# Two-layer transformer with three gated attention branches and convolutional gated feed-forward

A Trainium2 kernel in raw Bass, and a series of changes to it. Each change is traced through the code, then its result is given.

The kernel runs two layers over 512 tokens of width 1024, each with a mixer of 62 weight units followed by a gated feed-forward in two halves. Weights and activations are split into a high part by the Activation engine and a low part by the Vector engine, and the Tensor engine multiplies the parts into four rotating PSUM banks. The 64 attention steps are software-pipelined and spread over the mixer units by `N_STEPS` and `STEP0`, with `prob` buffers cycling through scores, softmax and transpose ahead of the product with V. Pool sums squares into `ssum`, from which the Tensor engine forms the mean square for each norm. Most cross-engine dependencies are semaphores wrapped in `Signal`, whose `at(layer, n)` gives the count that event n of a layer reaches.

## The inputs

The reference program's inputs, by name, type and shape:

~~~text
x: float32 [1, 512, 1024]
norm1_g: float32 [2, 1024]
w_in: float32 [2, 1024, 2308]
b_f: float32 [2, 4]
sinks: float32 [2, 8]
rel_bias: float32 [2, 4, 257]
w_gate: float32 [2, 1024, 3072]
b_gate: float32 [2, 3072]
w_br_a: float32 [2, 512, 1024]
w_br_b: float32 [2, 256, 1024]
w_br_c: float32 [2, 256, 1024]
w_out: float32 [2, 1024, 1024]
norm2_g: float32 [2, 1024]
w_up: float32 [2, 1024, 5632]
conv_w: float32 [2, 3, 5632]
conv_b: float32 [2, 5632]
w_down: float32 [2, 2816, 1024]
final_g: float32 [1024]
~~~

## The kernel

This version passes the check below. Parts that the changes do not touch are left out, as marked.

~~~python
from contextlib import ExitStack
import concourse.bass as bass
import numpy as np
from concourse import mybir
F32 = mybir.dt.float32
F32R = mybir.dt.float32r
ACT = mybir.ActivationFunctionType
ALU = mybir.AluOpType
P = 128
L = 2
S = 512
D = 1024
C = D // P
T = S // P
HD = 64
Q_SCALE = HD ** -0.5
EPS = 1e-6
A_PAIRS, B_PAIRS, C_PAIRS = 4, 2, 2
PAIRS = A_PAIRS + B_PAIRS + C_PAIRS
REL_CLIP = 128
EXT = P + S
D_FF = 2816
FF = D_FF // P
HALVES = (12, 10)
NEG = -1e30
LOWEST = -3e38
RAW = 4
SPL = 2
SLOT = 8 * P
WIN = [("win", i) for i in range(18)]
GATES = [u for b in range(3) for p in range(C // 2)
         for u in (("gate", b, 2 * p), ("gate", b, 2 * p + 1), ("proj", b, p))]
WOUT = [("wout", m) for m in range(C)]
MIX = WIN + GATES + WOUT
NMIX = len(MIX)
NUP = 2 * FF
NDOWN = 2 * 2 * C
UNITS = NMIX + NUP + NDOWN
PROJ_K = (A_PAIRS, B_PAIRS, C_PAIRS)
PROJ_K0 = (0, A_PAIRS, A_PAIRS + B_PAIRS)
Q_WIN = {0: 0, 1: 1, 2: 2, 3: 3, 6: 4, 7: 5, 12: 6, 13: 7}
K_WIN = {4: 0, 8: 1, 9: 2, 14: 3, 15: 4}
V_WIN = {5: 0, 10: 1, 11: 2, 16: 3, 17: 4}
ROPE = [0, 1, 2, 3, 4]
V_AT = {7: 0, 12: 1, 13: 2, 18: 3, 19: 4}
AUG_AT = 15
REL_AT = 14
F_AT = 2
STEPS = [(p, t, s) for p in range(PAIRS) for t in range(T) for s in range(2)]
NSTEP = len(STEPS)
TURN, PV = 3, 4
NPROB = TURN + 1
SPLIT_QK = [[("q", p, s, s) for s in range(2)] +
            [("k", max(0, p - 3), s, to) for s in range(2) for to in (s, 1 - s) if p == 0 or p >= A_PAIRS]
            for p in range(PAIRS)]
QK_AT = [sum(len(x) for x in SPLIT_QK[:p]) for p in range(PAIRS + 1)]
QK_UNIT = 6
FIRST_B = A_PAIRS * T * 2
FIRST_C = (A_PAIRS + B_PAIRS) * T * 2
def steps_per_unit():
    n = [0] * NMIX
    left = NSTEP + PV
    for u in range(NMIX):
        if u < 7:
            want = 0
        elif u < 18:
            want = 3
        elif u < 28:
            want = 2
        else:
            want = 1
        n[u] = min(want, left)
        left -= n[u]
    assert left == 0
    first = [sum(n[:u]) for u in range(NMIX)]
    return n, first
N_STEPS, STEP0 = steps_per_unit()
def groups_of_mixer():
# ... lines 79 to 91 left out
AHEAD, INSIDE, GMIX = groups_of_mixer()
NBANK = 4
assert GMIX % NBANK == 0 and NMIX % SPL == 0 and NUP % RAW == 0 and NDOWN % RAW == 0
def const_array():
    i, j = np.arange(P)[:, None], np.arange(2 * P)[None, :]
    chunk = S // 8
    parts = {}
    parts["ident"] = np.eye(P)
    parts["mean"] = np.full((P, P), 1.0 / D)
    age = (i // chunk + 2) - j // chunk
    parts["mask_a"] = np.where((age == 0) | (age == 1), 0.0, NEG)
    parts["mask_b"] = np.where(j[:, :P] // chunk <= i // chunk, 0.0, NEG)
    parts["mask_c"] = np.concatenate([np.zeros((P, S - P)), np.where(j[:, :P] <= i, 0.0, NEG)], 1)
    spread1 = np.zeros((P, 2))
    for f in range(4):
        for part in range(2):
            spread1[32 * f + 2 + part, 0] = spread1[32 * f + part, 1] = 1.0
    parts["spread1"] = spread1
    parts["minus"] = np.full((P, 1), -1.0)
    parts["eps"] = np.full((P, 1), EPS)
    return np.concatenate([parts[n] for n in CONST_AT], 1).astype(np.float32)
CONST_AT, CONST_COLS = {}, 0
for _name, _n in (("ident", P), ("mean", P), ("mask_a", 2 * P), ("mask_b", P), ("mask_c", S),
                  ("spread1", 2), ("minus", 1), ("eps", 1)):
    CONST_AT[_name] = (CONST_COLS, _n)
    CONST_COLS += _n
def spread_array():
    spread = np.zeros((4, 2, 2, P), np.float32)
    for f in range(4):
        for part in range(2):
            spread[f, 0, part, 32 * f + part] = 1.0
            spread[f, 1, part, 32 * f + 2 + part] = -1.0
    return spread.reshape(4, 4 * P)
def rotary_table():
    inv = np.float32(10000.0) ** (-np.arange(0, HD, 2, dtype=np.float32) / np.float32(HD))
    ang = np.arange(S, dtype=np.float32)[None, :] * inv.astype(np.float32)[:, None]
    rows = np.tile(ang, (P // (HD // 2), 1)).astype(np.float64)
    return np.stack([np.cos(rows), np.sin(rows)], 1).astype(np.float32)
def qk_items(i):
    p, j = i // (2 * T) + 1, i % (2 * T)
    return SPLIT_QK[p][j:j + 1] if p < PAIRS else []
def width(step):
    p, t, _ = STEPS[step]
    if p < A_PAIRS:
        return min(t + 1, 2) * P
    return (t + 1) * P
def unit_cols(u):
    return PROJ_K[u[1]] * 2 * P if u[0] == "proj" else SLOT
def raw_slot(n):
    return n % RAW if n < NMIX else (n - NMIX) % RAW
# ... lines 142 to 146 left out
RAW_PER_LAYER = [sum(raw_dmas(n) for n in range(UNITS) if raw_slot(n) == s) for s in range(RAW)]
RAW_AT_FFN = [sum(raw_dmas(n) for n in range(NMIX) if raw_slot(n) == s) for s in range(RAW)]
class Signal:
    def __init__(self, sem, per_layer, head=0):
        self.sem, self.per_layer, self.head = sem, per_layer, head
    def at(self, layer, n):
        return layer * self.per_layer + (n + 1 + self.head)
def build(nc, A):
    with ExitStack() as ctx:
        def sb(name, shape, dt=F32):
            return ctx.enter_context(nc.sbuf_tensor(name, shape, dt))
        def ps(name):
            return ctx.enter_context(nc.psum_tensor(name, [P, S], F32))
        def sem(name):
            return ctx.enter_context(nc.semaphore(name))
        def signal(name, per_layer, head=0):
            return Signal(sem(name), per_layer, head)
# ... lines 164 to 180 left out
        consts = sb("consts", [P, CONST_COLS])
        def const(name):
            at, n = CONST_AT[name]
            return consts[:, at:at + n]
# ... lines 185 to 201 left out
        rel_ext = nc.dram_tensor("rel_ext", [L * 4, P, EXT], F32, kind="Internal").ap()
# ... lines 203 to 214 left out
        MERGED_AT = [0, 1, 2, 3, 4, 5, 8, 9]
        def k_st(kc, s):
            return act2[:, PAIRS + 2 * (kc % 2) + s]
        HP = S + 2
# ... lines 219 to 275 left out
        rel_m = signal("rel_m", 4)
        scores = signal("scores", NSTEP, 1)
        s_max = signal("s_max", NSTEP, 2)
        s_neg = signal("s_neg", NSTEP, 1)
        s_exp = signal("s_exp", NSTEP)
        s_tot = signal("s_tot", FIRST_B)
        s_rcp = signal("s_rcp", NSTEP)
        s_norm = signal("s_norm", NSTEP)
        turned = signal("turned", NSTEP, NPROB)
        p_t = signal("p_t", NSTEP, 1)
        pv = signal("pv", NSTEP, 2)
        y_hi = signal("y_hi", PAIRS)
        y_lo = signal("y_lo", PAIRS, 1)
        gate_x = signal("gate_x", 3 * C)
        gate_t = signal("gate_t", 3 * C, 1)
# ... lines 291 to 294 left out
        hp = signal("hp", 2 * FF)
        pad0 = signal("pad0", 1)
        tap2 = signal("tap2", 2 * FF)
        tap1 = signal("tap1", 2 * FF)
# ... lines 299 to 310 left out
        dsl = bass.ds
        past_wait = {e: sem(f"past_wait_{e}") for e in ("sp", "dve", "pool")}
        def wait_alone(eng, name, sem_, value):
            eng.wait_ge(sem_, value)
            eng.sem_inc(past_wait[name], 1)
        def gain(row, m):
            return gains[:, dsl(row * C + m, 1)]
        def cpar(l, chunk, what):
            return conv[:, dsl(l * (2 * FF * 4) + chunk * 4 + what, 1)]
# ... lines 320 to 323 left out
        def raw_value_ffn(l, f, s):
            return 16 * RAW_PER_LAYER[s] * l + (16 * (RAW_AT_FFN[s] + 1) + 4 * (f - s))
# ... lines 326 to 343 left out
        def down_order(half):
            u = 0
            for m4 in range(0, C, 4):
                for part in range(2):
                    for m in range(m4, m4 + 4):
                        yield u, m, part
                        u += 1
# ... lines 351 to 367 left out
            def slot(s, lo, hi, ncol, cols):
                return raw[lo:hi, s, 0:cols].rearrange("p (c n) -> p c n", n=ncol)
            def one(ap):
                return ap.rearrange("l p c n -> p (l c) n")
# ... lines 372 to 458 left out
        def _(pe):
# ... lines 460 to 466 left out
            for c in range(C):
                if c % 2 == 0:
                    pe.wait_ge(x_in_s[c // 2], 16)
                if c >= 4:
                    pe.wait_ge(h_new.sem, c - 3)
                for t in range(T):
                    last = nc.tensor.transpose(bank[c % 4][:, t * P:(t + 1) * P], x_in[:, t, c * P:(c + 1) * P],
                                               ident[:, :])
                last.then_inc(x_turned, 1)
            pe.wait_ge(const_in, 48)
            def split_mm(out, col, s, xhi, xlo, start, stop, m=P):
                a, b = whi[:, s, col:col + m], wlo[:, s, col:col + m]
                mm(out, a, xhi, start=start, stop=False)
                mm(out, a, xlo, start=False, stop=False)
                return mm(out, b, xhi, start=False, stop=stop)
            def bank_free(l, g):
                if g < NBANK:
                    pe.wait_ge(h_new.sem, h_new.at(l, g - NBANK))
                else:
                    sig, e = freed[g - NBANK]
                    pe.wait_ge(sig.sem, sig.at(l, e))
            def mean_squares(l, e):
                pe.wait_ge(ssum_done.sem, ssum_done.at(l, e * C - 1))
                mm(bank_t[:, :], mean, ssum[:, :], start=True, stop=True).then_inc(ms.sem, 1)
            def step_scores(l, i):
                p, t, s = STEPS[i]
# ... lines 493 to 511 left out
            def step_turn(l, i):
                pe.wait_ge(s_norm.sem, s_norm.at(l, i))
                pe.wait_ge(p_t.sem, p_t.at(l, i - 1))
                if i == 0:
                    pe.wait_ge(v_done.sem, v_done.at(l, 0))
                for j in range(width(i) // P):
                    last = nc.tensor.transpose(bank_t[:, j * P:(j + 1) * P], prob[i % NPROB][:, j * P:(j + 1) * P],
                                               ident[:, :])
                last.then_inc(turned.sem, 1)
            def step_pv(l, i):
                p, t, s = STEPS[i]
                pe.wait_ge(p_t.sem, p_t.at(l, i))
                if (t, s) == (0, 0):
                    pe.wait_ge(y_lo.sem, y_lo.at(l, p - 1))
                vc = 0 if p < A_PAIRS else p - 3
                if (t, s) == (0, 0):
                    pe.wait_ge(v_done.sem, v_done.at(l, vc))
                nk = width(i) // P
                for j in range(nk):
                    last = mm(bank_y[s * HD:(s + 1) * HD, t * P:(t + 1) * P],
                              v[:, vc, t + 1 - nk + j, s * HD:(s + 1) * HD],
                              probT[i % 2][:, j * P:(j + 1) * P], start=j == 0, stop=j == nk - 1)
                last.then_inc(pv.sem, 1)
            def attention_step(l, i):
                if i < NSTEP:
                    step_scores(l, i)
                if TURN <= i < NSTEP + TURN:
                    step_turn(l, i - TURN)
                if PV <= i:
                    step_pv(l, i - PV)
# ... lines 542 to 546 left out
            def ahead(l, n):
                if n == F_AT:
                    pe.wait_ge(wf_lo_s.sem, wf_lo_s.at(l, 0))
                    pe.wait_ge(rms.sem, rms.at(l, 0))
                    for c in range(C):
                        mm(bank_t[0:4, :], wf_hi[:, c, :], hg[:, 0, c, :], start=c == 0, stop=False)
# ... lines 553 to 555 left out
                if V_AT.get(n) == 0:
                    pe.wait_ge(f_x.sem, f_x.at(l, 0))
                    turn_v(l, 0, bank_t).then_inc(v_turn.sem, 1)
                for kind, c, g in AHEAD[n]:
                    bank_free(l, g)
# ... lines 561 to 563 left out
                    else:
                        pe.wait_ge(spread_r, 1)
                        pe.wait_ge(f_lo.sem, f_lo.at(l, 0))
                        mm(bank[g % 4][:, :], spread[:, c, 0, :], f_part[0], start=True, stop=False)
                        mm(bank[g % 4][:, :], spread[:, c, 1, :], f_part[1], start=False, stop=True).then_inc(group.sem, 1)
            def mixer_tiles(u):
                if u[0] in ("win", "gate"):
# ... lines 571 to 577 left out
            def mixer_unit(l, n):
# ... lines 579 to 583 left out
                for i, (gi, col, xhi, xlo, start, stop) in enumerate(tiles):
# ... lines 585 to 593 left out
                    if stop:
                        last.then_inc(used.sem if i == len(tiles) - 1 else group.sem, 1)
                    while done < steps and (i + 1) * (steps + 1) >= (done + 1) * len(tiles) and i < len(tiles) - 1:
                        attention_step(l, STEP0[n] + done)
                        done += 1
                assert done == steps
            def up_unit(l, s, bank_wait, b, first=False):
                sig, e = bank_wait
                pe.wait_ge(sig.sem, sig.at(l, e))
                for c in range(C):
                    if first:
                        pe.wait_ge(hg_lo.sem, hg_lo.at(l, c))
                    last = split_mm(bank[b][:, :], c * P, s, hg[:, 0, c, :], hg[:, 1, c, :], c == 0, c == C - 1)
                last.then_inc(used.sem, 1)
            def up_pair(l, half, j, jj, first):
                f = UP0[half] + 2 * j
                for i in range(2):
                    pe.wait_ge(w_lo.sem, w_lo.at(l, NMIX + f + i))
                    lead = first and half == 0
                    if not isinstance(j, int) or j >= 2:
                        before = (hp, 2 * (PAIR0[half] + j) + i - NBANK)
                    else:
                        before = (h_mid if half else h_new, C - NBANK + 2 * j + i)
                    up_unit(l, i, before, 2 * jj + i, first=lead and i == 0)
                    if lead and i == 0:
                        mean_squares(l, 1)
            def down(l, half):
                nk = HALVES[half] // 2
                for u, m, part in down_order(half):
                    f = DOWN0[half] + u
                    pe.wait_ge(w_lo.sem, w_lo.at(l, NMIX + f))
                    if part == 0 and m < NBANK:
                        pe.wait_ge(hp.sem, hp.at(l, 2 * (PAIR0[half] + HALVES[half]) - NBANK + m))
                    elif part == 0:
                        done = (h_mid.sem, h_mid.at(l, m - NBANK)) if half == 0 else (h_new.sem, h_new.at(l, C + m - NBANK))
                        pe.wait_ge(*done)
                    for c in range(nk):
                        ch = part * nk + c
                        if m == 0:
                            pe.wait_ge(glu_lo.sem, glu_lo.at(l, PAIR0[half] + ch))
                        last = split_mm(bank[m % 4][:, :], c * P, f % SPL, act2[:, ch, 0, :], act2[:, ch, 1, :],
                                        part == 0 and c == 0, part == 1 and c == nk - 1)
                    last.then_inc(used.sem, 1)
# ... lines 637 to 664 left out
        def _(act):
# ... lines 666 to 668 left out
            def split_hi(l, n, s, r, arrived, cols):
                act.wait_ge(raw_in[r], arrived)
                act.wait_ge(used.sem, used.at(l, n - SPL))
                fn(whi[:, s, 0:cols], raw[:, r, 0:cols], ACT.Copy).then_inc(w_hi.sem, 1)
            def split_hi_mixer(l, n):
                split_hi(l, n, n % SPL, raw_slot(n), raw_value(l, n), unit_cols(MIX[n]))
            def split_hi_ffn(l, f, r, cols):
                split_hi(l, NMIX + f, r % SPL, r, raw_value_ffn(l, f, r), cols)
            def gained_hi(m, row, ready):
                act.wait_ge(h_new.sem, ready)
                fn(hg[:, 0, m, :], h[:, m, :], ACT.Copy, scale=gain(row, m)).then_inc(hg_hi.sem, 1)
            def square(m, ready, free_sq):
                act.wait_ge(h_new.sem, ready)
                if free_sq is not None:
                    act.wait_ge(ssum_done.sem, free_sq)
                fn(sq[m % 2][:, :], h[:, m, :], ACT.Square).then_inc(sq_done.sem, 1)
            def norm_chunk(l, e, m):
                row, ready = 2 * l + 1 + e, h_new.at(l, e * C + m)
# ... lines 687 to 690 left out
                if m == C - 1:
                    gained_hi(m, row, ready)
            def root(l, e):
                act.wait_ge(ms.sem, ms.at(l, e))
                fn(rt[:, :], bank_t[:, :], ACT.Sqrt, bias=eps).then_inc(rms.sem, 1)
            act.dma_start(ident, A["consts"][:, 0:P]).then_inc(ident_in, 16)
            act.dma_start(gains[:, :], A["gains"]).then_inc(gains_in, 16)
            act.dma_start(relr, A["rel_rev"]).then_inc(rel_in, 16)
            act.dma_start(consts[:, P:], A["consts"][:, P:]).then_inc(const_in, 16)
            act.dma_start(conv[:, :], A["conv"]).then_inc(const_in, 16)
            act.dma_start(spread_in, A["spread"]).then_inc(const_in, 16)
            act.wait_ge(gains_in, 16)
            for c in range(C):
                gained_hi(c, 0, c + 1)
                square(c, c + 1, c - 1 if c >= 2 else None)
                if c == 1:
                    split_hi(0, 0, 0, 0, 16, SLOT)
            act.wait_ge(const_in, 48)
            fn(spread[:, :, :, :].rearrange("p c i n -> p (c i n)"), spread_in, ACT.Copy).then_inc(spread_r, 1)
            def forget_abs(l):
                act.wait_ge(small_in, 16 * l + 16)
                act.wait_ge(f_x.sem, f_x.at(l, 0))
                fn(f_aux[0:4, :], f_lin[0:4, :], ACT.Abs, bias=small[0:4, 3 * C + 8:3 * C + 9]).then_inc(f_abs.sem, 1)
            def forget_exp(l):
                act.wait_ge(f_abs.sem, f_abs.at(l, 0))
                fn(f_aux[0:4, :], f_aux[0:4, :], ACT.Exp, scale=-1.0).then_inc(f_exp.sem, 1)
            def forget_log(l):
                act.wait_ge(f_exp.sem, f_exp.at(l, 0))
                fn(f_aux[0:4, :], f_aux[0:4, :], ACT.Ln, bias=1.0).then_inc(f_log.sem, 1)
            def forget_hi(l):
                act.wait_ge(f_sum.sem, f_sum.at(l, 0))
                fn(f_part[0], f_cum[0:4, :], ACT.Copy).then_inc(f_hi.sem, 1)
            def split_qk_hi(l, item):
                kind, c, s, to = item
# ... lines 725 to 727 left out
                if kind == "q":
                    fn(q_st[c][r, s, :], q[r, c, :], ACT.Copy).then_inc(qk_hi.sem, 1)
                else:
                    fn(k_st(c, s)[to * HD:(to + 1) * HD, 0, :], k[r, c, :], ACT.Copy).then_inc(qk_hi.sem, 1)
            def step_exp(l, i):
                p, _, s = STEPS[i]
# ... lines 734 to 740 left out
            def step_copy(l, i):
                w = width(i)
                act.wait_ge(turned.sem, turned.at(l, i))
                act.wait_ge(pv.sem, pv.at(l, i - 2))
                fn(probT[i % 2][:, 0:w], bank_t[:, 0:w], ACT.Copy).then_inc(p_t.sem, 1)
            def branch_hi(l, p):
                act.wait_ge(pv.sem, pv.at(l, 8 * p + 7))
                fn(act2[:, p, 0, :], bank_y[:, :], ACT.Copy).then_inc(y_hi.sem, 1)
            def attention_step(l, i):
                if TURN <= i < NSTEP + TURN:
                    step_copy(l, i - TURN)
                if PV <= i and (i - PV) % 8 == 7:
                    branch_hi(l, (i - PV) // 8)
                if i < NSTEP:
                    step_exp(l, i)
                for item in qk_items(i):
                    split_qk_hi(l, item)
# ... lines 758 to 767 left out
            def merged_hi(l, m):
                act.wait_ge(summed.sem, summed.at(l, 2 * C + m))
                fn(act2[:, MERGED_AT[m], 0, :], acc[m], ACT.Copy, scale=0.5).then_inc(m_hi.sem, 1)
            def after(l, n):
                u = MIX[n]
                if u[0] == "win" and u[1] in ROPE:
                    rotate(l, n)
                if u[0] == "gate":
                    e = u[1] * C + u[2]
                    if e == 0:
                        act.wait_ge(half_b.sem, half_b.at(l, 0))
                    act.wait_ge(gate_x.sem, gate_x.at(l, e))
                    t = tmp[u[2] % 2]
                    fn(t[:, :], t[:, :], ACT.Tanh, scale=0.5, bias=gate_b[:, e:e + 1]).then_inc(gate_t.sem, 1)
                if u[0] == "proj" and u[1] == 2:
                    for m in (2 * u[2], 2 * u[2] + 1):
                        merged_hi(l, m)
                if u[0] == "wout":
                    m = u[1]
                    norm_chunk(l, 0, m)
            def conv_tap2(l, i, jj, pair):
                act.wait_ge(hp.sem, hp.at(l, 2 * pair + i))
                act.wait_ge(glu_lo.sem, glu_lo.at(l, pair - 2))
                fn(cv[i][jj], hpad[i][jj][:, 2:HP], ACT.Identity, scale=cpar(l, i * FF + pair, 2),
                   bias=cpar(l, i * FF + pair, 3)).then_inc(tap2.sem, 1)
            def up_pair(l, half, j, jj, before):
                f, pair = UP0[half] + 2 * j, PAIR0[half] + j
                if not (half == 0 and isinstance(j, int) and j == 0):
                    split_hi_ffn(l, f, 2 * jj, SLOT)
                if half == 0 and isinstance(j, int) and j == 1:
                    root(l, 1)
                if before:
                    conv_tap2(l, 0, 1 - jj, pair - 1)
                split_hi_ffn(l, f + 1, 2 * jj + 1, SLOT)
                if before:
                    gated(l, half, j - 1, 1 - jj)
            def gated(l, half, j, jj):
                pair = PAIR0[half] + j
                conv_tap2(l, 1, jj, pair)
                act.wait_ge(tap0.sem, tap0.at(l, 2 * pair))
                fn(th[jj], cv[0][jj], ACT.Tanh, scale=0.5).then_inc(tanh.sem, 1)
                act.wait_ge(glu.sem, glu.at(l, pair))
                fn(act2[:, dsl(j, 1), 0, :].rearrange("p c s -> p (c s)"), th[jj], ACT.Copy).then_inc(glu_hi.sem, 1)
            with act.Fori(0, L) as l:
                for n in range(NMIX):
# ... lines 813 to 816 left out
                    if n == 0:
                        act.wait_ge(wf_in, 16 * l + 16)
                        fn(wf_hi[:, :, :], wf[:, :, :], ACT.Copy).then_inc(wf_hi_s.sem, 1)
                        root(l, 0)
                    if n > 0:
# ... lines 822 to 830 left out
                    if n == QK_UNIT:
                        for item in SPLIT_QK[0]:
                            split_qk_hi(l, item)
                    for i in range(N_STEPS[n]):
                        attention_step(l, STEP0[n] + i)
                after(l, NMIX - 1)
                for half in range(2):
                    last = HALVES[half] - 1
                    up_pair(l, half, 0, 0, False)
                    up_pair(l, half, 1, 1, True)
                    with act.Fori(1, HALVES[half] // 2) as it:
                        for jj in range(2):
                            up_pair(l, half, it * 2 + jj, jj, True)
                    cols = HALVES[half] // 2 * P
                    done = [None, None]
                    for u, m, part in down_order(half):
                        f = DOWN0[half] + u
# ... lines 848 to 859 left out
            act.wait_ge(ms.sem, ms.at(L, 0))
            fn(stat[:, 0, :], bank_t[:, 0:T], ACT.Sqrt, bias=eps).then_inc(rms.sem, 1)
            act.wait_ge(rrms_fin, 1)
            for i in range(1, 2 * T, 2):
                act.wait_ge(t_fin, i + 1)
                fn(out_st[:, i // 2, S:2 * S], bank[i % 4][:, :], ACT.Copy, scale=stat[:, 1, i // 2:i // 2 + 1]).then_inc(o_fin_a, 1)
        @block.vector
        def _(dve):
# ... lines 868 to 900 left out
            def split_lo_ffn(l, f, r, cols):
                split_lo(l, NMIX + f, r % SPL, r, cols)
            def norm_lo(l, e, m, row):
                dve.wait_ge(hg_hi.sem, hg_hi.at(l, e))
                ve.scalar_tensor_tensor(out=hg[:, 1, m, :], in0=h[:, m, :], scalar=gain(row, m), in1=hi_f[:, m, :],
                                        op0=ALU.mult, op1=ALU.subtract).then_inc(hg_lo.sem, 1)
            def scale_tables(l):
                dve.wait_ge(rt_done.sem, rt_done.at(l, 0))
                dve.wait_ge(tab_in, 16 * l + 16)
                for i in range(2):
                    ve.tensor_tensor(tab[:, i, :], tab[:, i, :], rt[:, :], ALU.mult).then_inc(tab_r.sem, 1)
                dve.wait_ge(tab_r.sem, tab_r.at(l, 1))
            def forget_x(l):
                dve.wait_ge(f_ps.sem, f_ps.at(l, 0))
                ve.tensor_tensor(f_lin[0:4, :], bank_t[0:4, :], rt[0:4, :], ALU.mult).then_inc(f_x.sem, 1)
            def forget_sum(l):
                dve.wait_ge(f_abs.sem, f_abs.at(l, 0))
# ... lines 918 to 931 left out
            def split_qk_lo(l, n, item):
                kind, c, s, to = item
                r = slice(s * HD, (s + 1) * HD)
                dve.wait_ge(qk_hi.sem, qk_hi.at(l, n))
                if kind == "q":
                    other = slice((1 - s) * HD, (2 - s) * HD)
                    ve.tensor_tensor(q_st[c][other, s, :], q[r, c, :], q_st[c][r, s, :].bitcast(F32),
                                     ALU.subtract).then_inc(qk_lo.sem, 1)
                else:
                    ve.tensor_tensor(k_st(c, s)[to * HD:(to + 1) * HD, 1, :], k[r, c, :],
                                     k_st(c, s)[r, 0, :].bitcast(F32), ALU.subtract).then_inc(qk_lo.sem, 1)
            def step_max(l, i):
                p, t, s = STEPS[i]
                w, r = width(i), i % 4
                if i == FIRST_B:
                    dve.wait_ge(rel_m.sem, rel_m.at(l, 3))
                if p < A_PAIRS:
                    bias = mask_a[:, 2 * P - w:2 * P]
                elif p < A_PAIRS + B_PAIRS:
                    bias = rel[:, 2 * (p - A_PAIRS) + s, S - w:S]
                else:
                    bias = mask_c[:, S - w:S]
                dve.wait_ge(scores.sem, scores.at(l, i))
                wait_alone(dve, "dve", turned.sem, turned.at(l, i - NPROB))
                ve.tensor_tensor_reduce(out=prob[i % NPROB][:, 0:w], in0=bank_s[i % 2][:, 0:w], in1=bias, scale=1.0,
                                        scalar=LOWEST, op0=ALU.add, op1=ALU.max,
                                        accum_out=mx[:, r:r + 1]).then_inc(s_max.sem, 1)
                dve.wait_ge(s_max.sem, s_max.at(l, i))
                if p < A_PAIRS:
                    head = p + A_PAIRS * s
                    if i == 0:
                        dve.wait_ge(small_in, 16 * l + 16)
                    ve.tensor_scalar(nmx[:, r:r + 1], mx[:, r:r + 1], small[:, 3 * C + head:3 * C + head + 1], -1.0,
                                     ALU.max, ALU.mult).then_inc(s_neg.sem, 1)
                else:
                    ve.tensor_scalar(nmx[:, r:r + 1], mx[:, r:r + 1], -1.0, None, ALU.mult).then_inc(s_neg.sem, 1)
            def step_norm(l, i):
                p, _, _ = STEPS[i]
                w, r = width(i), i % 4
                dve.wait_ge(s_exp.sem, s_exp.at(l, i))
                if p < A_PAIRS:
                    ve.tensor_tensor(sums[:, r:r + 1], sums[:, r:r + 1], sink_e[:, r:r + 1], ALU.add).then_inc(s_tot.sem, 1)
                    dve.wait_ge(s_tot.sem, s_tot.at(l, i))
                ve.reciprocal(rsum[:, r:r + 1], sums[:, r:r + 1]).then_inc(s_rcp.sem, 1)
                dve.wait_ge(s_rcp.sem, s_rcp.at(l, i))
                ve.tensor_scalar(prob[i % NPROB][:, 0:w], prob[i % NPROB][:, 0:w], rsum[:, r:r + 1], None,
                                 ALU.mult).then_inc(s_norm.sem, 1)
            def branch_lo(l, p):
                dve.wait_ge(y_hi.sem, y_hi.at(l, p))
                ve.tensor_tensor(act2[:, p, 1, :], bank_y[:, :], act2[:, p, 0, :].bitcast(F32),
                                 ALU.subtract).then_inc(y_lo.sem, 1)
            def attention_step(l, i):
                if i < NSTEP:
                    step_max(l, i)
                if PV <= i and (i - PV) % 8 == 7:
                    branch_lo(l, (i - PV) // 8)
                if 1 <= i < NSTEP + 1:
                    step_norm(l, i - 1)
                for item in qk_items(i - 1):
                    p = (i - 1) // (2 * T) + 1
                    split_qk_lo(l, QK_AT[p] + SPLIT_QK[p].index(item), item)
            def ahead(l, n):
                if n == F_AT:
                    forget_x(l)
                if V_AT.get(n) == 0:
                    dve.wait_ge(v_turn.sem, v_turn.at(l, 0))
                    ve.tensor_copy(v[:, 0].rearrange("p t d -> p (t d)"), bank_t[:, :]).then_inc(v_done.sem, 1)
                for kind, c, g in AHEAD[n]:
                    if kind == "v":
# ... lines 1001 to 1006 left out
            def after(l, n):
                u, g = MIX[n], INSIDE[n][0]
                b = bank[g % 4]
                if u[0] == "wout" and u[1] > 0:
                    norm_lo(l, u[1] - 1, u[1] - 1, 2 * l + 1)
                if u[0] != "proj":
                    dve.wait_ge(used.sem, used.at(l, n))
                if u[0] == "win":
                    i = u[1]
                    if i in ROPE:
                        scale = Q_SCALE if i in Q_WIN else 1.0
                        dst = q[:, Q_WIN[i], :] if i in Q_WIN else k[:, K_WIN[i], :]
                        dve.wait_ge(rotated.sem, rotated.at(l, i))
                        ve.scalar_tensor_tensor(out=dst, in0=b[:, :], scalar=scale, in1=tab[:, 0, :],
                                                op0=ALU.mult, op1=ALU.mult).then_inc(rope_cos.sem, 1)
                        ve.tensor_tensor(rot[:, :], rot[:, :], tab[:, 1, :], ALU.mult).then_inc(rope_sin.sem, 1)
                        dve.wait_ge(rope_cos.sem, rope_cos.at(l, i))
                        dve.wait_ge(rope_sin.sem, rope_sin.at(l, i))
                        ve.tensor_tensor(dst, dst, rot[:, :], ALU.add).then_inc(qkv.sem, 1)
                    elif i in Q_WIN:
                        ve.scalar_tensor_tensor(out=q[:, Q_WIN[i], :], in0=b[:, :], scalar=Q_SCALE, in1=rt[:, :],
                                                op0=ALU.mult, op1=ALU.mult).then_inc(qkv.sem, 1)
                    elif i in K_WIN:
                        ve.tensor_tensor(k[:, K_WIN[i], :], b[:, :], rt[:, :], ALU.mult).then_inc(qkv.sem, 1)
                    else:
                        dve.wait_ge(v_turn.sem, v_turn.at(l, V_WIN[i] - 1))
                        ve.tensor_tensor(vt[:, :], b[:, :], rt[:, :], ALU.mult).then_inc(qkv.sem, 1)
                elif u[0] == "gate":
                    ve.tensor_tensor(tmp[u[2] % 2][:, :], b[:, :], rt[:, :], ALU.mult).then_inc(gate_x.sem, 1)
                elif u[0] == "proj":
                    for i in range(2):
                        m = 2 * u[2] + i
                        e = u[1] * C + m
                        bi = bank[INSIDE[n][i] % 4]
                        t = tmp[m % 2]
                        if i == 0:
                            dve.wait_ge(group.sem, group.at(l, 2 + e // 2))
                        else:
                            dve.wait_ge(used.sem, used.at(l, n))
                        dve.wait_ge(gate_t.sem, gate_t.at(l, e))
                        if u[1] == 0:
                            ve.scalar_tensor_tensor(out=acc[m], in0=t[:, :], scalar=1.0, in1=bi[:, :],
                                                    op0=ALU.add, op1=ALU.mult).then_inc(summed.sem, 1)
                        else:
                            ve.scalar_tensor_tensor(out=t[:, :], in0=t[:, :], scalar=1.0, in1=bi[:, :],
                                                    op0=ALU.add, op1=ALU.mult).then_inc(prod.sem, 1)
                            dve.wait_ge(prod.sem, prod.at(l, e - C))
                            ve.tensor_tensor(acc[m], acc[m], t[:, :], ALU.add).then_inc(summed.sem, 1)
                    if u[1] == 2:
                        for m in (2 * u[2], 2 * u[2] + 1):
                            dve.wait_ge(m_hi.sem, m_hi.at(l, m))
                            ve.scalar_tensor_tensor(out=act2[:, MERGED_AT[m], 1, :], in0=acc[m], scalar=0.5,
                                                    in1=act2[:, MERGED_AT[m], 0, :].bitcast(F32),
                                                    op0=ALU.mult, op1=ALU.subtract).then_inc(m_lo.sem, 1)
                else:
                    m = u[1]
                    ve.tensor_tensor(h[:, m, :], h[:, m, :], b[:, :], ALU.add).then_inc(h_new.sem, 1)
                    if m == C - 1:
                        norm_lo(l, m, m, 2 * l + 1)
            def hp_evac(l, half, i, j, jj):
                dve.wait_ge(used.sem, used.at(l, NMIX + UP0[half] + 2 * j + i))
                ve.tensor_tensor(hpad[i][jj][:, 2:HP], bank[2 * jj + i][:, :], rt[:, :], ALU.mult).then_inc(hp.sem, 1)
            def taps(l, half, i, j, jj):
                pair = PAIR0[half] + j
# ... lines 1071 to 1077 left out
            def gated(l, half, j, jj):
                pair = PAIR0[half] + j
                taps(l, half, 1, j, jj)
                dve.wait_ge(tanh.sem, tanh.at(l, pair))
                ve.scalar_tensor_tensor(out=th[jj], in0=th[jj], scalar=1.0, in1=cv[0][jj],
                                        op0=ALU.add, op1=ALU.mult).then_inc(silu.sem, 1)
                dve.wait_ge(silu.sem, silu.at(l, pair))
                dve.wait_ge(tap0.sem, tap0.at(l, 2 * pair + 1))
                ve.scalar_tensor_tensor(out=th[jj], in0=th[jj], scalar=0.5, in1=cv[1][jj],
                                        op0=ALU.mult, op1=ALU.mult).then_inc(glu.sem, 1)
            def gated_lo(l, half, j, jj):
                pair = PAIR0[half] + j
                dve.wait_ge(glu_hi.sem, glu_hi.at(l, pair))
                to = act2[:, dsl(j, 1), :, :].rearrange("p c i s -> p (c i) s")
                ve.tensor_tensor(to[:, 1, :], th[jj], to[:, 0, :].bitcast(F32), ALU.subtract).then_inc(glu_lo.sem, 1)
            def down_evac(l, half, u, m):
                if half == 1 and m > 0:
                    norm_lo(l, C + m - 1, m - 1, 2 * l + 2)
                dve.wait_ge(used.sem, used.at(l, NMIX + DOWN0[half] + u))
                ve.tensor_tensor(h[:, m, :], h[:, m, :], bank[m % NBANK][:, :],
                                 ALU.add).then_inc(h_new.sem if half else h_mid.sem, 1)
            def up_pair(l, half, j, jj, before, before2):
                f = UP0[half] + 2 * j
                if not (half == 0 and isinstance(j, int) and j == 0):
                    split_lo_ffn(l, f, 2 * jj, SLOT)
                if before2:
                    gated_lo(l, half, j - 2, jj)
                elif before and half == 0:
                    ve.memset(pads[:, :, 0:2], 0.0).then_inc(pad0.sem, 1)
                    dve.wait_ge(pad0.sem, pad0.at(l, 0))
                    dve.wait_ge(rt_done.sem, rt_done.at(l, 1))
                    hp_evac(l, half, 0, 0, 0)
                if before:
                    taps(l, half, 0, j - 1, 1 - jj)
                    hp_evac(l, half, 1, j - 1, 1 - jj)
                elif half == 1:
                    down_evac(l, 0, 2 * C - 1, C - 1)
                split_lo_ffn(l, f + 1, 2 * jj + 1, SLOT)
                if before:
                    gated(l, half, j - 1, 1 - jj)
                if before or half == 1:
                    hp_evac(l, half, 0, j, jj)
            def halve_gate_bias(l):
                dve.wait_ge(small_in, 16 * l + 16)
                ve.tensor_scalar(gate_b[:, :], small[:, 0:3 * C], 0.5, None, ALU.mult).then_inc(half_b.sem, 1)
            dve.wait_ge(const_in, 48)
            with dve.Fori(0, L) as l:
                for n in range(NMIX):
                    if n + 1 < NMIX:
                        split_lo_mixer(l, n + 1)
                    else:
                        split_lo_ffn(l, 0, 0, SLOT)
                    if n == 0:
                        dve.wait_ge(wf_hi_s.sem, wf_hi_s.at(l, 0))
                        ve.tensor_tensor(wf_lo[:, :, :], wf[:, :, :], wf_hi[:, :, :].bitcast(F32),
                                         ALU.subtract).then_inc(wf_lo_s.sem, 1)
                        continue
                    if n == 1:
                        scale_tables(l)
                    if n == F_AT + 3:
                        forget_sum(l)
                    if n == F_AT + 4:
                        forget_lo(l)
# ... lines 1141 to 1181 left out
            for c in range(C):
                dve.wait_ge(sq_done.sem, sq_done.at(L, c - C))
                ve.tensor_scalar(h[:, c, :], h[:, c, :], gain(2 * L, c), None, ALU.mult).then_inc(y_fin, 1)
            dve.wait_ge(rms.sem, rms.at(L, 0))
            ve.reciprocal(stat[:, 1, :], stat[:, 0, :]).then_inc(rrms_fin, 1)
            dve.wait_ge(rrms_fin, 1)
            for i in range(0, 2 * T, 2):
# ... lines 1189 to 1192 left out
        def _(pool):
            def add_square(m, ready, own):
                if m == 0:
                    wait_alone(pool, "pool", sq_done.sem, ready)
                    nc.gpsimd.tensor_copy(ssum[:, :], sq[0][:, :]).then_inc(ssum_done.sem, 1)
                else:
                    pool.wait_ge(sq_done.sem, ready)
                    pool.wait_ge(ssum_done.sem, own)
                    nc.gpsimd.tensor_tensor(ssum[:, :], ssum[:, :], sq[m % 2][:, :], ALU.add).then_inc(ssum_done.sem, 1)
            for m in range(C):
                add_square(m, m + 1, m)
            pool.wait_ge(ext_ready, 1)
            copies = ext[:, 0:EXT].rearrange("h (o s) -> h o s", o=1).to_broadcast([L * 4, P, EXT])
            pool.dma_start(rel_ext[:, :, :], copies).then_inc(rel_out, 16)
            with pool.Fori(0, L) as l:
                for e in range(2):
                    wait_alone(pool, "pool", rms.sem, rms.at(l, e))
                    nc.gpsimd.tensor_tensor(rt[:, :], rt[:, :], const("minus").to_broadcast([P, S]), ALU.pow).then_inc(rt_done.sem, 1)
                    for m in range(C):
                        add_square(m, sq_done.at(l, e * C + m), ssum_done.at(l, e * C + m - 1))
def kernel(**inputs):
    import concourse.bacc as bacc
    from concourse.bass_utils import run_bass_kernel_spmd
    a = {name: np.ascontiguousarray(x) for name, x in inputs.items()}
    def chunks(x):
        x = x.reshape(*x.shape[:-1], -1, P)
        return np.moveaxis(x, -1, 0)
    norms = np.stack([a["norm1_g"], a["norm2_g"]], 1).reshape(2 * L, D)
    small = np.zeros((L, P, 3 * C + 9), np.float32)
    small[:, :, 0:3 * C] = np.moveaxis(chunks(a["b_gate"]), 0, 1)
    small[:, :, 3 * C:3 * C + 8] = a["sinks"][:, None, :]
    small[:, 0:4, 3 * C + 8] = a["b_f"]
# ... lines 1225 to 1237 left out
    for name, x in arrays.items():
        arrays[name] = np.ascontiguousarray(x)
        aps[name] = nc.dram_tensor(f"in_{name}", x.shape, F32, kind="ExternalInput").ap()
    aps["out"] = nc.dram_tensor("out_0", (1, S, D), F32, kind="ExternalOutput").ap()
# ... lines 1242 to 1245 left out
~~~

## The check

Each version is built for the chip and then run in the instruction-level simulator with its race detector on. The run must end, and the outputs must be finite and agree with the reference within bounds. A version can fail by a data race (a PSUM bank conflict among them), a semaphore race, a deadlock, NaN or inf, wrong values, a read of memory that it has not written, or a refusal by the build. The simulator fills memory that was never written with NaN and refuses most reads of bytes that still belong to an earlier tile.

## Change 1, to the kernel above

This one passes the check and is taken as given; some later changes start from it.

~~~diff
--- before.py
+++ after.py
@@ -107,12 +107,11 @@
         for part in range(2):
             spread1[32 * f + 2 + part, 0] = spread1[32 * f + part, 1] = 1.0
     parts["spread1"] = spread1
-    parts["minus"] = np.full((P, 1), -1.0)
     parts["eps"] = np.full((P, 1), EPS)
     return np.concatenate([parts[n] for n in CONST_AT], 1).astype(np.float32)
 CONST_AT, CONST_COLS = {}, 0
 for _name, _n in (("ident", P), ("mean", P), ("mask_a", 2 * P), ("mask_b", P), ("mask_c", S),
-                  ("spread1", 2), ("minus", 1), ("eps", 1)):
+                  ("spread1", 2), ("eps", 1)):
     CONST_AT[_name] = (CONST_COLS, _n)
     CONST_COLS += _n
 def spread_array():
@@ -128,8 +127,8 @@
     rows = np.tile(ang, (P // (HD // 2), 1)).astype(np.float64)
     return np.stack([np.cos(rows), np.sin(rows)], 1).astype(np.float32)
 def qk_items(i):
-    p, j = i // (2 * T) + 1, i % (2 * T)
-    return SPLIT_QK[p][j:j + 1] if p < PAIRS else []
+    p, j = i // (2 * T) + 1, i % (2 * T) - 1
+    return SPLIT_QK[p][j:j + 1] if p < PAIRS and j >= 0 else []
 def width(step):
     p, t, _ = STEPS[step]
     if p < A_PAIRS:
@@ -904,6 +903,9 @@
                 dve.wait_ge(hg_hi.sem, hg_hi.at(l, e))
                 ve.scalar_tensor_tensor(out=hg[:, 1, m, :], in0=h[:, m, :], scalar=gain(row, m), in1=hi_f[:, m, :],
                                         op0=ALU.mult, op1=ALU.subtract).then_inc(hg_lo.sem, 1)
+            def reciprocal_rms(l, e):
+                dve.wait_ge(rms.sem, rms.at(l, e))
+                ve.reciprocal(rt[:, :], rt[:, :]).then_inc(rt_done.sem, 1)
             def scale_tables(l):
                 dve.wait_ge(rt_done.sem, rt_done.at(l, 0))
                 dve.wait_ge(tab_in, 16 * l + 16)
@@ -983,10 +985,10 @@
             def attention_step(l, i):
                 if i < NSTEP:
                     step_max(l, i)
+                if 1 <= i < NSTEP + 1:
+                    step_norm(l, i - 1)
                 if PV <= i and (i - PV) % 8 == 7:
                     branch_lo(l, (i - PV) // 8)
-                if 1 <= i < NSTEP + 1:
-                    step_norm(l, i - 1)
                 for item in qk_items(i - 1):
                     p = (i - 1) // (2 * T) + 1
                     split_qk_lo(l, QK_AT[p] + SPLIT_QK[p].index(item), item)
@@ -1103,6 +1105,7 @@
                 if before2:
                     gated_lo(l, half, j - 2, jj)
                 elif before and half == 0:
+                    reciprocal_rms(l, 1)
                     ve.memset(pads[:, :, 0:2], 0.0).then_inc(pad0.sem, 1)
                     dve.wait_ge(pad0.sem, pad0.at(l, 0))
                     dve.wait_ge(rt_done.sem, rt_done.at(l, 1))
@@ -1131,6 +1134,7 @@
                         dve.wait_ge(wf_hi_s.sem, wf_hi_s.at(l, 0))
                         ve.tensor_tensor(wf_lo[:, :, :], wf[:, :, :], wf_hi[:, :, :].bitcast(F32),
                                          ALU.subtract).then_inc(wf_lo_s.sem, 1)
+                        reciprocal_rms(l, 0)
                         continue
                     if n == 1:
                         scale_tables(l)
@@ -1206,8 +1210,6 @@
             pool.dma_start(rel_ext[:, :, :], copies).then_inc(rel_out, 16)
             with pool.Fori(0, L) as l:
                 for e in range(2):
-                    wait_alone(pool, "pool", rms.sem, rms.at(l, e))
-                    nc.gpsimd.tensor_tensor(rt[:, :], rt[:, :], const("minus").to_broadcast([P, S]), ALU.pow).then_inc(rt_done.sem, 1)
                     for m in range(C):
                         add_square(m, sq_done.at(l, e * C + m), ssum_done.at(l, e * C + m - 1))
 def kernel(**inputs):
~~~

## Change 2, on top of change 1

~~~diff
--- before.py
+++ after.py
@@ -954,8 +954,8 @@
                 else:
                     bias = mask_c[:, S - w:S]
                 dve.wait_ge(scores.sem, scores.at(l, i))
-                wait_alone(dve, "dve", turned.sem, turned.at(l, i - NPROB))
-                ve.tensor_tensor_reduce(out=prob[i % NPROB][:, 0:w], in0=bank_s[i % 2][:, 0:w], in1=bias, scale=1.0,
+                wait_alone(dve, "dve", turned.sem, turned.at(l, i - 3))
+                ve.tensor_tensor_reduce(out=prob[i % 3][:, 0:w], in0=bank_s[i % 2][:, 0:w], in1=bias, scale=1.0,
                                         scalar=LOWEST, op0=ALU.add, op1=ALU.max,
                                         accum_out=mx[:, r:r + 1]).then_inc(s_max.sem, 1)
                 dve.wait_ge(s_max.sem, s_max.at(l, i))
@@ -976,7 +976,7 @@
                     dve.wait_ge(s_tot.sem, s_tot.at(l, i))
                 ve.reciprocal(rsum[:, r:r + 1], sums[:, r:r + 1]).then_inc(s_rcp.sem, 1)
                 dve.wait_ge(s_rcp.sem, s_rcp.at(l, i))
-                ve.tensor_scalar(prob[i % NPROB][:, 0:w], prob[i % NPROB][:, 0:w], rsum[:, r:r + 1], None,
+                ve.tensor_scalar(prob[i % 3][:, 0:w], prob[i % 3][:, 0:w], rsum[:, r:r + 1], None,
                                  ALU.mult).then_inc(s_norm.sem, 1)
             def branch_lo(l, p):
                 dve.wait_ge(y_hi.sem, y_hi.at(l, p))
~~~

The change makes `step_max` and `step_norm` index `prob` by `i % 3` instead of `i % NPROB`, and makes `step_max` wait for `turned` of step `i - 3`. Two things are to be checked: whether the wait on `turned` can be met and covers the last read of the buffer being overwritten, and whether `step_max`, `step_exp`, `step_norm` and `step_turn` all use the same `prob` buffer for a step.

`turned` has head `NPROB` = 4, so `turned.at(0, i - 3)` is i + 2. Steps 0 to 2 ask for 2, 3 and 4, which the head covers. Step 3 asks for 5, which is `step_turn(0)`. PE issues that transpose in its attention step 3, after `s_norm` of step 0, which Vector raises in its attention step 1. The wait can be met, and it covers `step_turn(0)`, the transpose that read `prob[0]` before `step_max(3)` writes it again.

The indices part at the same step. `step_max(3)` writes `prob[3 % 3]`, which is `prob[0]`, and `step_norm` scales that same buffer. The diff touches neither `step_exp` nor `step_turn`. `step_turn` still reads `prob[i % NPROB]`, and `step_exp` belongs to the buffer that the version it starts from gave each step, since it works between `step_max` and `step_norm` there. For step 3 that is `prob[3]`.

Before the change, the raw scores are the first thing put into `prob[3]`, and i % 3 only takes the values 0, 1 and 2. `prob[3]` never receives any scores, so step 3's consumers read memory that the kernel has not written.

Verdict: it reads memory that it has not written, or goes out of bounds.

Result: the version read memory that it had not written, or went out of bounds.

~~~text
RuntimeError: Attempt to read data for sbuf tensor prob3 (id: 23) accessed memory that's uninitialized
~~~

## Change 3, to the kernel above

~~~diff
--- before.py
+++ after.py
@@ -281,7 +281,7 @@
         s_tot = signal("s_tot", FIRST_B)
         s_rcp = signal("s_rcp", NSTEP)
         s_norm = signal("s_norm", NSTEP)
-        turned = signal("turned", NSTEP, NPROB)
+        turned = signal("turned", NSTEP, 3)
         p_t = signal("p_t", NSTEP, 1)
         pv = signal("pv", NSTEP, 2)
         y_hi = signal("y_hi", PAIRS)
@@ -473,7 +473,7 @@
                     last = nc.tensor.transpose(bank[c % 4][:, t * P:(t + 1) * P], x_in[:, t, c * P:(c + 1) * P],
                                                ident[:, :])
                 last.then_inc(x_turned, 1)
-            pe.wait_ge(const_in, 48)
+            pe.wait_ge(const_in, 32)
             def split_mm(out, col, s, xhi, xlo, start, stop, m=P):
                 a, b = whi[:, s, col:col + m], wlo[:, s, col:col + m]
                 mm(out, a, xhi, start=start, stop=False)
@@ -515,7 +515,7 @@
                 if i == 0:
                     pe.wait_ge(v_done.sem, v_done.at(l, 0))
                 for j in range(width(i) // P):
-                    last = nc.tensor.transpose(bank_t[:, j * P:(j + 1) * P], prob[i % NPROB][:, j * P:(j + 1) * P],
+                    last = nc.tensor.transpose(bank_t[:, j * P:(j + 1) * P], prob[i % 3][:, j * P:(j + 1) * P],
                                                ident[:, :])
                 last.then_inc(turned.sem, 1)
             def step_pv(l, i):
~~~

The change sets the head of `turned` to 3, makes `step_turn` read `prob[i % 3]`, and lowers the Tensor engine's wait on `const_in` from 48 to 32. Two things are to be checked: whether `step_turn` reads the `prob` buffer that `step_max` and `step_norm` filled for that step, and whether `const_in` at 32 guarantees that the `consts` columns the Tensor engine reads have landed.

`step_max(3)` and `step_norm(3)` fill `prob[3 % NPROB]`, which is `prob[3]`, while `step_turn(3)` now reads `prob[3 % 3]`, which is `prob[0]`. The head of 3 changes only the counting: `turned.at(0, 0)` becomes 4, still the mark of `step_turn(0)`. From step 3 on, the transpose takes another step's buffer wherever `i % 3` and `i % NPROB` differ. This is a real fault, but it lies in the attention of the layer loop, behind the `const_in` wait that PE meets right after the input transposes.

Three DMAs on the Activation queue add 16 each to `const_in`: `consts[:, P:]`, `conv` and `spread_in`. The value 48 names all three, but 32 is reached by any two. The Trainium skill's DMA page states that completion is not FIFO per issuing engine and that DMAs sharing a semaphore can fill each other's count.

The wait may therefore pass on `conv` and `spread_in` with `consts` still in flight. Columns 128 to 255 of `consts` are `mean`, which `mean_squares` multiplies. Which DMAs satisfy the wait is undetermined: a semaphore race, and on a chip a possible read of constants not yet landed.

Verdict: it fails with a semaphore race.

Result: the version failed with a semaphore race.

~~~text
SemaphoreRace: PE (I-1280) waits for semaphore $106 const_in >= 32, which can be met by Activation (I-5369) (incremented it to 16), Activation (I-5370) (incremented it to 32) and also by Activation (I-5370) (incremented it to 32), Activation (I-5371) (incremented it to 48): on hardware the wait may pass after either.
~~~

## Change 4, on top of change 1

~~~diff
--- before.py
+++ after.py
@@ -127,8 +127,8 @@
     rows = np.tile(ang, (P // (HD // 2), 1)).astype(np.float64)
     return np.stack([np.cos(rows), np.sin(rows)], 1).astype(np.float32)
 def qk_items(i):
-    p, j = i // (2 * T) + 1, i % (2 * T) - 1
-    return SPLIT_QK[p][j:j + 1] if p < PAIRS and j >= 0 else []
+    p, j = i // (2 * T) + 1, i % (2 * T)
+    return SPLIT_QK[p][j:j + 1] if p < PAIRS else []
 def width(step):
     p, t, _ = STEPS[step]
     if p < A_PAIRS:
@@ -603,6 +603,8 @@
                     if first:
                         pe.wait_ge(hg_lo.sem, hg_lo.at(l, c))
                     last = split_mm(bank[b][:, :], c * P, s, hg[:, 0, c, :], hg[:, 1, c, :], c == 0, c == C - 1)
+                    if first and c == C // 2:
+                        mean_squares(l, 1)
                 last.then_inc(used.sem, 1)
             def up_pair(l, half, j, jj, first):
                 f = UP0[half] + 2 * j
@@ -614,8 +616,6 @@
                     else:
                         before = (h_mid if half else h_new, C - NBANK + 2 * j + i)
                     up_unit(l, i, before, 2 * jj + i, first=lead and i == 0)
-                    if lead and i == 0:
-                        mean_squares(l, 1)
             def down(l, half):
                 nk = HALVES[half] // 2
                 for u, m, part in down_order(half):
@@ -793,8 +793,6 @@
                 f, pair = UP0[half] + 2 * j, PAIR0[half] + j
                 if not (half == 0 and isinstance(j, int) and j == 0):
                     split_hi_ffn(l, f, 2 * jj, SLOT)
-                if half == 0 and isinstance(j, int) and j == 1:
-                    root(l, 1)
                 if before:
                     conv_tap2(l, 0, 1 - jj, pair - 1)
                 split_hi_ffn(l, f + 1, 2 * jj + 1, SLOT)
@@ -835,7 +833,11 @@
                 after(l, NMIX - 1)
                 for half in range(2):
                     last = HALVES[half] - 1
+                    if half == 0:
+                        fn(stat[:, 1, 0:1], eps, ACT.Sqrt)
                     up_pair(l, half, 0, 0, False)
+                    if half == 0:
+                        root(l, 1)
                     up_pair(l, half, 1, 1, True)
                     with act.Fori(1, HALVES[half] // 2) as it:
                         for jj in range(2):
@@ -985,10 +987,10 @@
             def attention_step(l, i):
                 if i < NSTEP:
                     step_max(l, i)
+                if PV <= i and (i - PV) % 8 == 7:
+                    branch_lo(l, (i - PV) // 8)
                 if 1 <= i < NSTEP + 1:
                     step_norm(l, i - 1)
-                if PV <= i and (i - PV) % 8 == 7:
-                    branch_lo(l, (i - PV) // 8)
                 for item in qk_items(i - 1):
                     p = (i - 1) // (2 * T) + 1
                     split_qk_lo(l, QK_AT[p] + SPLIT_QK[p].index(item), item)
@@ -1105,8 +1107,6 @@
                 if before2:
                     gated_lo(l, half, j - 2, jj)
                 elif before and half == 0:
-                    reciprocal_rms(l, 1)
-                    ve.memset(pads[:, :, 0:2], 0.0).then_inc(pad0.sem, 1)
                     dve.wait_ge(pad0.sem, pad0.at(l, 0))
                     dve.wait_ge(rt_done.sem, rt_done.at(l, 1))
                     hp_evac(l, half, 0, 0, 0)
@@ -1120,6 +1120,9 @@
                     gated(l, half, j - 1, 1 - jj)
                 if before or half == 1:
                     hp_evac(l, half, 0, j, jj)
+                else:
+                    reciprocal_rms(l, 1)
+                    ve.memset(pads[:, :, 0:2], 0.0).then_inc(pad0.sem, 1)
             def halve_gate_bias(l):
                 dve.wait_ge(small_in, 16 * l + 16)
                 ve.tensor_scalar(gate_b[:, :], small[:, 0:3 * C], 0.5, None, ALU.mult).then_inc(half_b.sem, 1)
~~~

The change restores the earlier `qk_items` and `branch_lo` order, moves `mean_squares(l, 1)` and `root(l, 1)` earlier, adds a Sqrt into `stat`, and issues `reciprocal_rms(l, 1)` and the `pads` memset one `up_pair` sooner. Two things are to be checked: whether `rms` can reach the awaited value without later Vector work, and whether the memset follows the last earlier read of those `pads` columns.

`reciprocal_rms(l, 1)` now ends Vector's first `up_pair` of half 0 and waits for `rms.at(l, 1)`. `root(l, 1)` raises it after `ms.at(l, 1)`, which PE's `mean_squares` raises after c = 4 of the first `up_unit`. That point needs `w_lo` of unit 62, whose split Vector issues at n = 61, `hg_lo` up to chunk 4, and Pool's eight sums. These rest on the mixer's `h_new` counts and squares. Activation's `split_hi_ffn` in front of `root` needs `used` of unit 61. All the Vector work involved precedes the wait, so no circle forms. The inversion raises `rt_done` to `rt_done.at(l, 1)` before the next `up_pair` asks for it.

The memset writes columns 0:2 of `pads`. `conv_tap2` on Activation reads only `2:HP`, and `hp_evac` writes only `2:HP`. The taps that read shifted columns run on Vector, and in `gated` Vector itself waits for `tap0` of each pair, which covers the previous layer's. The memset also follows the `rms` wait, which implies that Activation passed `root(l, 1)` and PE completed `mean_squares(l, 1)`, both behind the mixer's work. `pad0` is awaited before the first `hp_evac`.

Verdict: it passes the check.

Result: the version passed the check.
